# A change to a kernel

A Trainium2 kernel in raw Bass. Each change is traced through the code before it is run; then its result is given, and at the end why.

## The inputs

From the reference program:

~~~python
D_MODEL = 1024
BATCH = 1
SEQ = 512
DEPTH = 2
HEAD_DIM = 64
NSA_HEADS = 8
NSA_KV_GROUPS = 1
NSA_HPG = NSA_HEADS // NSA_KV_GROUPS
SB_HEADS = 4
SB_HEAD_DIM = 128
ROPE_THETA = 500000.0
ROT_DIM = HEAD_DIM // 4
CMP_BLOCK = 32
CMP_STRIDE = 16
CMP_HIDDEN = 256
SEL_BLOCK = 64
SEL_TOP_N = 8
WINDOW = 512
Q_BLOCK = 128
D_FF = 4 * D_MODEL
RMS_EPS = 1e-6
NSA_W = NSA_HEADS * HEAD_DIM
KV_W = NSA_KV_GROUPS * HEAD_DIM
SB_W = SB_HEADS * SB_HEAD_DIM
IN_W = NSA_W + 6 * KV_W + 3 * NSA_HEADS + 3 * SB_W + 2 * D_MODEL
GRID_W = 64
CTX_LEN = 256
N_MIXERS = 2
D_FF_2 = 4 * D_MODEL
N_MOD = 6
NORM_EPS = 1e-6
MLA_HEADS = 8
MLA_NOPE = 128
MLA_ROPE = 64
MLA_V = 128
MLA_Q_RANK = 384
MLA_KV_RANK = 256
ROPE_BASE = 10000.0
GLA_HEADS = 4
GLA_DK = D_MODEL // 2 // GLA_HEADS
GLA_DV = D_MODEL // GLA_HEADS
GLA_GATE_RANK = 16
GLA_TAU = 16.0
GLA_CHUNK = 64
_drawn_inputs = setup_inputs
def setup_inputs(seed=0):
    out = dict(first_inputs(seed))
    for name, value in second_inputs(seed + 1).items():
        if name != "x":
            out[name + "_2"] = value
    return out
def setup_inputs(seed=0):
    import zlib
    import numpy as np
    out = dict(_drawn_inputs(seed))
    spreads = {}
    factors = {'ctx_2': 2.671,
     'norm_g_2': 5.792,
     'mla_g_q_2': 8.0,
     'mla_g_kv_2': 8.0,
     'gla_b_gate_2': 6.349,
     'gla_g_o_2': 8.0}
    for name, (base, spread) in spreads.items():
        noise = np.random.default_rng([zlib.crc32(name.encode()), seed]).standard_normal(out[name].shape)
        drawn = base * np.exp(spread * noise) if base else spread * noise
        out[name] = jnp.asarray(drawn.astype(out[name].dtype))
    for name, factor in factors.items():
        out[name] = (out[name] * factor).astype(out[name].dtype)
    return out
~~~

## The kernel

This version passes the check below. Parts that the changes do not touch are left out, as marked.

~~~python
from contextlib import ExitStack, contextmanager
import numpy as np
import concourse.bass as bass
from concourse import mybir
F32 = mybir.dt.float32
F32R = mybir.dt.float32r
I32 = mybir.dt.int32
U32 = mybir.dt.uint32
ALU = mybir.AluOpType
ACT = mybir.ActivationFunctionType
AX_X = mybir.AxisListType.X
P = 128
D = 1024
KT = D // P
SEQ = 512
CTX = 256
TOK = SEQ + CTX
DEPTH = 2
UNIT = 2048
EPS = 1e-6
NEG = -1e30
HD = 64
HEADS = 8
SBH = 4
CMP_T, CMP_S = 32, 16
NC = (SEQ - CMP_T) // CMP_S + 1
# ... lines 27 to 76 left out
def axial_table():
    f = np.float32
    inv = (f(10000.0) ** (-np.arange(0, 32, 2, dtype=f) / f(32))).astype(f)
    tok = np.arange(SEQ)
# ... lines 81 to 84 left out
def inv_freq_column():
    inv = np.power(np.float32(500000.0), np.arange(8, dtype=np.float32) * np.float32(-2.0 / 16)).astype(np.float32)
# ... lines 87 to 90 left out
def load_unit(sp, k, n, src, width=UNIT, it=0, per=0):
    if n >= 2:
        sp.wait_ge(k.w_hi, n - 1 + per * it)
        sp.wait_ge(k.w_lo, n - 1 + per * it)
    sp.dma_start(k.raw[:, n % 2, 0:width], src).then_inc(k.w_loaded[n % 2], 16)
def split_hi(act, k, n, used=None, width=UNIT, it=0, per=0):
    act.wait_ge(k.w_loaded[n % 2], 16 * (n // 2 + 1) + 8 * per * it)
    if used is not None:
        act.wait_ge(*used)
    act.activation(k.whi[:, n % 2, 0:width], k.raw[:, n % 2, 0:width], ACT.Copy).then_inc(k.w_hi, 1)
def split_lo(dve, k, n, width=UNIT, it=0, per=0):
    dve.wait_ge(k.w_hi, n + 1 + per * it)
    dve.tensor_tensor(k.wlo[:, n % 2, 0:width], k.raw[:, n % 2, 0:width],
                      k.whi[:, n % 2, 0:width].bitcast(F32), ALU.subtract).then_inc(k.w_lo, 1)
def unit_ready(pe, k, n, it=0, per=0):
# ... lines 106 to 108 left out
        pe.matmul(out, whi, xhi, start=start, stop=False)
        pe.matmul(out, whi, xlo, start=False, stop=False)
    for out, (xhi, xlo) in zip(outs, xs):
        last = pe.matmul(out, wlo, xhi, start=False, stop=stop)
# ... lines 113 to 115 left out
def tile_out(k, slot, tok):
    base = slot * 512 * len(chunks(tok))
    return base, [k.ps[:, base + c0:base + c0 + w] for c0, w in chunks(tok)]
def dense_tile(pe, k, outs, w_tiles, x_hi, x_lo, tok, x_wait=None):
    for i, (whi, wlo) in enumerate(w_tiles):
        if x_wait is not None:
            x_wait(i)
        xs = [(x_hi[:, i, c0:c0 + w], x_lo[:, i, c0:c0 + w]) for c0, w in chunks(tok)]
        last = mm3(pe, outs, whi, wlo, xs, i == 0, i == len(w_tiles) - 1)
    return last
def unit_tiles(k, n, off, kt, cols, m):
    out = []
    for i in range(kt):
        a = off + i * cols + m * P
# ... lines 130 to 159 stand in the diff
        for c0, w in chunks(self.tok):
# ... lines 161 to 176 stand in the diff
        self.scaled, self.hi_done, self.lo_done = [k.sem(f"{name}_{s}") for s in ("scaled", "hi_done", "lo_done")]
    def dve(self, dve):
        k, n = self.k, self.norm
        kt = n.kt
        np_ = len(self.parts)
        def lo(t):
            dve.wait_ge(self.hi_done, np_ * (t + 1))
            for c0, w, scale, shift in self.parts:
                src = k.sqt[:, t % 2, c0:c0 + w]
                hi = self.hi[:, t, c0:c0 + w].bitcast(F32)
                dst = self.lo[:, t, c0:c0 + w]
                if shift is None:
                    dve.tensor_tensor(dst, src, hi, ALU.subtract).then_inc(self.lo_done, 1)
                else:
                    dve.scalar_tensor_tensor(dst, src, shift[:, t:t + 1], hi, ALU.add,
                                             ALU.subtract).then_inc(self.lo_done, 1)
        for t in range(kt):
            if t >= 2:
# ... lines 195 to 201 stand in the diff
        lo(kt - 1)
    def act(self, act):
        k, n = self.k, self.norm
        np_ = len(self.parts)
        for t in range(n.kt):
            act.wait_ge(self.scaled, np_ * (t + 1))
            for c0, w, scale, shift in self.parts:
                act.activation(self.hi[:, t, c0:c0 + w], k.sqt[:, t % 2, c0:c0 + w], ACT.Identity,
                               bias=0.0 if shift is None else shift[:, t:t + 1]).then_inc(self.hi_done, 1)
    def pe_wait(self, pe, t):
        pe.wait_ge(self.lo_done, len(self.parts) * (t + 1))
class Residual:
    def __init__(self, k, name, norm, x, parts):
        self.k, self.norm, self.x, self.parts = k, norm, x, parts
        self.scaled, self.even, self.odd = [k.sem(f"{name}_{s}") for s in ("scaled", "even", "odd")]
    def add(self, e, t, sem):
        n = self.norm
        e.wait_ge(self.scaled, len(self.parts) * (t + 1))
        e.tensor_tensor(self.x[:, t, 0:n.tok], self.x[:, t, 0:n.tok], n.src[:, t, 0:n.tok], ALU.add).then_inc(sem, 1)
    def dve(self, dve):
        n = self.norm
# ... lines 223 to 229 stand in the diff
        for t in range(1, self.norm.kt, 2):
# ... lines 231 to 242 stand in the diff
    for i in range(KT):
        x_wait(i)
        xs = [(k.hhi[:, i, c0:c0 + cw], k.hlo[:, i, c0:c0 + cw]) for c0, cw in chunks(tok)]
        for j in range(count):
# ... lines 247 to 249 left out
def stage_qkv(nc, k, b, stream, first_unit):
    norm = Norm(k, "n1", k.x, KT, SEQ, 5)
    normed = Normed(k, "h1", norm, k.hhi, k.hlo, [(0, SEQ, b.g[:, 0, :], None)])
    ready, taken = k.sem("qkv_ready"), k.sem("qkv_taken")
    ring, tiles = 4, 2 * UNITS_QKV - 4 + 2 * QT
    n0 = first_unit
    with nc.Block() as block:
        @block.sync
# ... lines 258 to 269 stand in the diff
            for u in range(1, UNITS_QKV):
                n = n0 + u
# ... lines 272 to 280 left out
                else:
                    for t in range(QT):
                        pe.wait_ge(taken, j - ring + 1)
                        out = k.ps[:, (j % ring) * 512:(j % ring) * 512 + 256]
                        for i in range(KT):
                            w = (k.whi[:, n % 2, i * 256:(i + 1) * 256], k.wlo[:, n % 2, i * 256:(i + 1) * 256])
                            last = mm3(pe, [out], k.hhi[:, i, t * P:(t + 1) * P], k.hlo[:, i, t * P:(t + 1) * P],
                                       [w], i == 0, i == KT - 1)
                        last.then_inc(ready, 1)
# ... lines 290 to 304 stand in the diff
                nonlocal j
                act.wait_ge(ready, j + 1)
                for i, (dst, rows, cols) in enumerate(pairs):
                    last = act.activation(dst, k.ps[rows, (j % ring) * 512 + cols.start:(j % ring) * 512 + cols.stop],
                                          ACT.Copy, scale=scale)
# ... lines 310 to 335 left out
def stage_rope(nc, k, b):
    turned, half1, half2, rotated = k.sem("rope_turned"), k.sem("rope_cos"), k.sem("rope_sin"), k.sem("rope_done")
    gated, flipped = k.sem("gate_sigmoid"), k.sem("value_flipped")
    srcs = [b.q[:, i, :] for i in range(4)] + [b.kk[:, i, :] for i in range(2)]
    dsts = [b.qr[:, i, :] for i in range(4)] + [b.kr[:, i, :] for i in range(2)]
    with nc.Block() as block:
        @block.tensor
        def _(pe):
            for i, src in enumerate(srcs):
                pe.matmul(k.ps[:, i * 512:(i + 1) * 512], k.c["rope_perm"], src, start=True, stop=True).then_inc(turned, 1)
            for t in range(QT):
                pe.transpose(k.ps[:, 3072 + t * P:3072 + (t + 1) * P], b.vv[:, t * P:(t + 1) * P], k.c["ident"]).then_inc(flipped, 1)
            pe.wait_ge(gated, 1)
            for t in range(QT):
                pe.transpose(k.ps[:, 3584 + t * 24:3584 + (t + 1) * 24], b.gate_t[0:24, t * P:(t + 1) * P],
                             k.c["ident"][0:24, 0:24]).then_inc(flipped, 1)
        @block.gpsimd
        def _(pool):
            for i, src in enumerate(srcs):
                if i >= 2:
                    pool.wait_ge(rotated, i - 1)
                pool.tensor_tensor(k.sqt[:, i % 2, 0:SEQ], src, b.cos, ALU.mult).then_inc(half1, 1)
        @block.vector
        def _(dve):
            for i, dst in enumerate(dsts):
                dve.wait_ge(turned, i + 1)
                if i:
                    dve.wait_ge(rotated, i)
                dve.tensor_tensor(k.acc[:, 0:SEQ], k.ps[:, i * 512:(i + 1) * 512], b.sin, ALU.mult).then_inc(half2, 1)
                dve.wait_ge(half2, i + 1)
                dve.wait_ge(half1, i + 1)
                dve.tensor_tensor(dst, k.acc[:, 0:SEQ], k.sqt[:, i % 2, 0:SEQ], ALU.add).then_inc(rotated, 1)
        @block.scalar
        def _(act):
            act.activation(b.gate_t[0:24, :], b.gate_t[0:24, :], ACT.Sigmoid).then_inc(gated, 1)
            act.wait_ge(flipped, QT)
            act.activation(b.v[:, :, :].rearrange("p a b -> p (a b)"), k.ps[:, 3072:3584], ACT.Copy)
            act.wait_ge(flipped, 2 * QT)
            act.activation(b.gate[:, :, :].rearrange("p a b -> p (a b)"), k.ps[:, 3584:3584 + 96], ACT.Copy)
def stage_compress(nc, k, b, stream, n0):
    added, made_hi, made_lo, zeroed = k.sem("cmp_pe_added"), k.sem("cmp_hi"), k.sem("cmp_lo"), k.sem("cmp_zeroed")
    hidden, gelu, outs_ready = k.sem("cmp_hidden"), k.sem("cmp_gelu"), k.sem("cmp_out")
    small = k.sem("cmp_small")
# ... lines 379 to 381 left out
        def _(sp):
            for c in range(2):
                for r in range(2 if c == 0 else 1):
                    sp.dma_start(b.w2[:, c, :, 64 * r:64 * r + 64],
                                 b.w2_src[c].rearrange("(h p) n -> p h n", p=P)).then_inc(small, 16)
                sp.dma_start(b.pe[:, c, :], b.pe_src[c]).then_inc(small, 16)
            for n in range(n0 + 2, n0 + UNITS_CMP + 2):
                load_unit(sp, k, n, stream(n))
# ... lines 390 to 503 left out
        def _(act):
            for t in range(QT):
                act.wait_ge(masked, t + 1)
                s = b.pc[:, t, :, 0:NC]
                act.activation(s, s, ACT.Exp, scale=HD ** -0.5).then_inc(expd, 1)
            for h in range(HEADS):
                act.wait_ge(flipped, h + 1)
                a = 2048 + (h % 4) * 512
                act.activation(b.pct[0:NC, h, :], k.ps[0:NC, a:a + 512], ACT.Copy).then_inc(copied, 1)
def stage_causal_attention(nc, k, b, ada):
# ... lines 514 to 521 left out
    with nc.Block() as block:
# ... lines 523 to 604 left out
        def _(dve):
            with dve.Fori(0, HEADS // 2) as it:
# ... lines 607 to 612 left out
                def top(u):
# ... lines 614 to 618 left out
                    diag = both[:, :, t * P:w]
# ... lines 620 to 623 left out
                def scale(u):
# ... lines 625 to 654 left out
        def _(act):
            with act.Fori(0, HEADS // 2) as it:
                def exps(u):
# ... lines 658 to 661 left out
                    for br in range(2):
                        a = (u % 2) * 1024 + br * 512
                        last = act.activation(b.p[:, u % 2, br, 0:w], k.ps[:, a:a + w], ACT.Exp,
                                              bias=b.sst[:, u % 2, 1, br:br + 1], scale=HD ** -0.5,
# ... lines 666 to 781 left out
def stage_merge(nc, k, b, stream, n0):
# ... lines 783 to 786 left out
    with nc.Block() as block:
        @block.sync
        def _(sp):
            with sp.Fori(0, TURNS) as it:
                for u in range(per):
                    load_unit(sp, k, n0 + u + 2, stream(n0 + u + 2 + per * it), it=it, per=per)
# ... lines 793 to 843 left out
        def _(dve):
            split_lo(dve, k, n0)
            split_lo(dve, k, n0 + 1)
            def turn(it, last_turn):
                for pr in range(PAIRS):
                    base = PAIRS * it + pr
                    for u in range(3):
                        if u == 2:
                            for m in range(2):
                                dve.wait_ge(s["ready"], 8 * base + 5 + m)
                                dve.wait_ge(s["taken_a"], 4 * base + 4)
                                dve.tensor_tensor(b.gt[:, m, :], k.ps[:, (4 + m) * 512:(5 + m) * 512], b.gt[:, m, :],
                                                  ALU.mult).then_inc(s["taken_v"], 1)
                            for m in range(2):
                                dve.wait_ge(s["ready"], 8 * base + 7 + m)
                                dve.wait_ge(s["taken_v"], 4 * base + 2)
                                dve.tensor_tensor(b.mt[:, m, :], k.ps[:, (6 + m) * 512:(7 + m) * 512], b.gt[:, 2 + m, :],
                                                  ALU.mult).then_inc(s["part"], 1)
# ... lines 862 to 878 left out
def stage_project(nc, k, name, stream, n0, xhi, xlo, y, tok, last_unit):
    ready, taken = k.sem(f"{name}_ready"), k.sem(f"{name}_taken")
    ring = 4
    with nc.Block() as block:
        @block.sync
        def _(sp):
            for n in range(n0 + 2, min(n0 + 4 + 2, last_unit)):
                load_unit(sp, k, n, stream(n))
        @block.tensor
        def _(pe):
            for j in range(KT):
                if j % 2 == 0:
                    unit_ready(pe, k, n0 + j // 2)
                if j >= ring:
                    pe.wait_ge(taken, j - ring + 1)
                _, outs = tile_out(k, j % ring, tok)
                last = dense_tile(pe, k, outs, unit_tiles(k, n0 + j // 2, 0, KT, 256, j % 2), xhi, xlo, tok)
                last.then_inc(ready, 1)
        @block.vector
        def _(dve):
            for u in range(4):
                split_lo(dve, k, n0 + u)
        @block.scalar
        def _(act):
            split_hi(act, k, n0)
            split_hi(act, k, n0 + 1)
            for j in range(KT):
                act.wait_ge(ready, j + 1)
                base, _ = tile_out(k, j % ring, tok)
                act.activation(y[:, j, 0:tok], k.ps[:, base:base + tok], ACT.Copy).then_inc(taken, 1)
                if j % 2 and j // 2 + 2 < 4:
                    split_hi(act, k, n0 + j // 2 + 2, (ready, j + 1))
    return n0 + 4
# ... lines 912 to 918 stand in the diff
    ring = 4
    T1, T2 = 4, KT
    last_u = n0 + UNITS_FF
    with nc.Block() as block:
        @block.sync
        def _(sp):
            with sp.Fori(0, FF_GROUPS - 1) as it:
                for u in range(4):
                    load_unit(sp, k, n0 + u + 2, stream(n0 + u + 2 + 4 * it), it=it, per=4)
            for n in range(last_u - 2, min(last_u + 2, last_unit)):
# ... lines 929 to 940 stand in the diff
                for j in range(2 if first else 0, T1 + T2):
                    u = j // 2 if j < T1 else 2 + (j - T1) // 4
# ... lines 943 to 959 left out
            group(0, True)
            with pe.Fori(1, FF_GROUPS) as it:
# ... lines 962 to 969 stand in the diff
                    act.wait_ge(s["squared"], T1 * it + j + 1)
                    act.activation(hid_hi[:, j, 0:tok], k.sqt[:, j % 2, 0:tok], ACT.Copy).then_inc(s["hid_hi"], 1)
                for j in range(T1):
# ... lines 973 to 976 left out
                    act.activation(k.sqt[:, j % 2, 0:tok], k.ps[:, base:base + tok], ACT.Relu).then_inc(s["relu"], 1)
# ... lines 978 to 984 left out
                group(it, False)
# ... lines 986 to 996 stand in the diff
                    dve.wait_ge(s["relu"], T1 * it + j + 1)
                    sq = k.sqt[:, j % 2, 0:tok]
                    dve.tensor_tensor(sq, sq, sq, ALU.mult).then_inc(s["squared"], 1)
                    dve.wait_ge(s["hid_hi"], T1 * it + j + 1)
                    dve.tensor_tensor(hid_lo[:, j, 0:tok], sq, hid_hi[:, j, 0:tok].bitcast(F32),
                                      ALU.subtract).then_inc(s["hid_lo"], 1)
                    if j % 2:
                        split_lo(dve, k, n0 + j // 2 + 2, it=it, per=4)
                for j in range(T2):
                    dve.wait_ge(s["ready"], (T1 + T2) * it + T1 + j + 1)
                    base, _ = tile_out(k, (T1 + j) % ring, tok)
                    src = k.ps[:, base:base + tok]
                    if first:
                        dve.tensor_copy(y[:, j, 0:tok], src).then_inc(s["added"], 1)
                    else:
                        dve.tensor_tensor(y[:, j, 0:tok], src, y[:, j, 0:tok], ALU.add).then_inc(s["added"], 1)
                    if j % 4 == 3 and not last_group:
                        split_lo(dve, k, n0 + 4 + j // 4, it=it, per=4)
# ... lines 1015 to 1019 left out
def stage_residual(nc, k, name, y, tok, post):
    norm = Norm(k, f"{name}_p", y, KT, tok, 5)
    res = Residual(k, f"{name}_r", norm, k.x, post)
# ... lines 1023 to 1035 stand in the diff
            res.pool(pool)
def stage_rope_tables(nc, k, b, positions, inv_freq):
    loaded, chain, sined = k.sem("rt_loaded"), k.sem("rt_chain"), k.sem("rt_sin")
# ... lines 1039 to 1042 left out
    with nc.Block() as block:
        @block.sync
        def _(sp):
            sp.dma_start(b.pos_i, positions.partition_broadcast(P)).then_inc(loaded, 16)
            sp.dma_start(b.inv, inv_freq).then_inc(loaded, 16)
# ... lines 1048 to 1070 left out
        def _(act):
            act.wait_ge(sined, 1)
            act.activation(b.sin, b.sin, ACT.Sin)
            act.activation(b.cos, b.cos, ACT.Sin)
# ... lines 1075 to 1077 left out
MLA_SCALE = float(192 ** -0.5)
def stage_modulation(nc, k, b, a, stream):
    loaded, biased, scales = k.sem("mod_loaded"), k.sem("mod_biased"), k.sem("mod_scales")
    with nc.Block() as block:
        @block.sync
        def _(sp):
            for dst, src in ((b.ada_b, a["ada_b"]), (b.g, a["norm_g2"]), (b.axial, a["axial"]), (b.g_q, a["g_q"]),
                             (b.g_kv, a["g_kv"]), (b.g_o, a["g_o"])):
                sp.dma_start(dst, src).then_inc(loaded, 16)
            load_unit(sp, k, 0, stream(0))
            load_unit(sp, k, 1, stream(1))
        @block.vector
        def _(dve):
# ... lines 1091 to 1094 left out
            for l in range(DEPTH):
                for j, (m, plus) in enumerate(((1, 1.0), (2, 0.0), (4, 1.0), (5, 0.0))):
                    g = b.g[:, l, j, :].unsqueeze(2).to_broadcast([P, KT, 2])
                    dve.scalar_tensor_tensor(b.sc[:, 4 * l + j, :, :], b.mod[:, 6 * l + m, :, :], plus, g, ALU.add,
                                             ALU.mult).then_inc(scales, 1)
            dve.wait_ge(scales, 4 * DEPTH)
def parts_of(b, layer, norm, tok, shift=None):
    out = []
    for v, (c0, w) in enumerate(((0, SEQ), (SEQ, CTX))):
        if c0 < tok:
            part = (c0, w, b.sc[:, 4 * layer + norm, :, v])
            out.append(part if shift is None else part + (b.mod[:, 6 * layer + shift, :, v],))
    return out
def stage_norm_dense(nc, k, name, stream, n0, n_units, width, cols, out, tok, parts):
    norm = Norm(k, f"{name}_n", k.x, KT, tok, 5)
    normed = Normed(k, f"{name}_h", norm, k.hhi, k.hlo, parts)
    ready, taken = k.sem(f"{name}_ready"), k.sem(f"{name}_taken")
    ring, per = 4, cols // P
    with nc.Block() as block:
        @block.sync
# ... lines 1115 to 1126 stand in the diff
                if j % per == 0:
                    unit_ready(pe, k, n0 + j // per)
                if j >= ring:
                    pe.wait_ge(taken, j - ring + 1)
                _, outs = tile_out(k, j % ring, tok)
                last = dense_tile(pe, k, outs, unit_tiles(k, n0 + j // per, 0, KT, cols, j % per), k.hhi, k.hlo, tok)
# ... lines 1133 to 1147 stand in the diff
                base, _ = tile_out(k, j % ring, tok)
                act.activation(out[:, j, 0:tok], k.ps[:, base:base + tok], ACT.Copy).then_inc(taken, 1)
                if j % per == per - 1 and j // per + 2 < n_units:
                    split_hi(act, k, n0 + j // per + 2, (ready, j + 1), width)
    return n0 + n_units
def stage_norm(nc, k, name, src, kt, hi, lo, scale):
    norm = Norm(k, f"{name}_n", src, kt, TOK, 5)
    normed = Normed(k, f"{name}_h", norm, hi, lo, [(0, TOK, scale, None)])
# ... lines 1156 to 1169 stand in the diff
    with nc.Block() as block:
        @block.tensor
        def _(pe):
            pe.matmul(k.ps[:, 0:SEQ], k.c["axial_perm"], src[:, 0:SEQ], start=True, stop=True).then_inc(turned, 1)
        @block.gpsimd
        def _(pool):
            pool.tensor_tensor(k.sqt[:, 0, 0:SEQ], src[:, 0:SEQ], b.axial[:, 0, :], ALU.mult).then_inc(half1, 1)
        @block.scalar
        def _(act):
            act.activation(b.krope[:, SEQ:TOK], src[:, SEQ:TOK], ACT.Copy)
        @block.vector
        def _(dve):
            dve.wait_ge(turned, 1)
            dve.tensor_tensor(k.acc[:, 0:SEQ], k.ps[:, 0:SEQ], b.axial[:, 1, :], ALU.mult).then_inc(half2, 1)
            dve.wait_ge(half2, 1)
            dve.wait_ge(half1, 1)
            dve.tensor_tensor(b.krope[:, 0:SEQ], k.acc[:, 0:SEQ], k.sqt[:, 0, 0:SEQ], ALU.add)
def stage_latent_attention(nc, k, b, stream, n0):
    names = ("projected", "taken_a", "taken_v", "raw", "turned", "half1", "half2", "rotated", "scored", "maxed",
             "expd", "scaled", "flipped", "copied_a", "copied_v", "summed", "hi_done", "lo_done", "chain")
    s = {n: k.sem(f"la_{n}") for n in names}
# ... lines 1191 to 1197 left out
    with nc.Block() as block:
        @block.sync
        def _(sp):
            with sp.Fori(0, MH // 2) as it:
                for hd in range(2):
                    load_unit(sp, k, n0 + hd + 2, stream(n0 + hd + 2 + 2 * it), it=it, per=2)
        def head(pe, hd, H, it):
# ... lines 1205 to 1237 left out
            def flips(u):
                _, w = keys(u)
                pe.wait_ge(s["scaled"], U * H + u + 1)
# ... lines 1241 to 1265 left out
        def _(pe):
            with pe.Fori(0, MH // 2) as it:
                for hd in range(2):
                    head(pe, hd, 2 * it + hd, it)
        @block.gpsimd
        def _(pool):
            with pool.Fori(0, MH) as H:
                pool.wait_ge(s["raw"], H + 1)
                pool.tensor_tensor(b.qcos, b.qraw, b.axial[:, 0, :], ALU.mult).then_inc(s["half1"], 1)
        def head_v(dve, hd, H, it, last_head):
# ... lines 1276 to 1296 left out
            def scale(u):
# ... lines 1298 to 1300 left out
                dve.tensor_scalar(b.p[:, u % 2, 0:w], b.p[:, u % 2, 0:w], b.st[:, u % 2, 3:4], None,
                                  ALU.mult).then_inc(s["scaled"], 1)
            def copy(u):
                if u < QT:
                    dve.wait_ge(s["flipped"], U * H + u + 1)
                    if u >= 2:
                        dve.wait_ge(s["summed"], U * H + u - 1)
# ... lines 1308 to 1322 left out
        def _(dve):
            split_lo(dve, k, n0, MLA_U)
            with dve.Fori(0, MH // 2 - 1) as it:
                for hd in range(2):
                    head_v(dve, hd, 2 * it + hd, it, False)
            for hd in range(2):
                head_v(dve, hd, MH - 2 + hd, MH // 2 - 1, hd == 1)
        def head_a(act, hd, H, it, last_head):
# ... lines 1331 to 1334 left out
            act.activation(b.qraw, k.ps[:, 1024:1536], ACT.Copy).then_inc(s["raw"], 1)
# ... lines 1336 to 1340 left out
            def exps(u):
# ... lines 1342 to 1346 left out
                act.activation(b.p[:, u % 2, 0:w], k.ps[:, base:base + w], ACT.Exp, bias=b.st[:, u % 2, 1:2],
                               scale=MLA_SCALE, accum_out=b.st[:, u % 2, 2:3]).then_inc(s["expd"], 1)
            def copy(u):
# ... lines 1350 to 1352 left out
                if u >= 2:
                    act.wait_ge(s["summed"], U * H + u - 1)
# ... lines 1355 to 1361 left out
            act.wait_ge(s["summed"], U * (H + 1))
            act.activation(k.hhi[:, H, :], k.ps[:, 3072:3072 + TOK], ACT.Copy).then_inc(s["hi_done"], 1)
        @block.scalar
        def _(act):
            split_hi(act, k, n0, width=MLA_U)
            with act.Fori(0, MH // 2 - 1) as it:
                for hd in range(2):
                    head_a(act, hd, 2 * it + hd, it, False)
            for hd in range(2):
                head_a(act, hd, MH - 2 + hd, MH // 2 - 1, hd == 1)
    return n0 + MH
def stage_gla_heads(nc, k, b, a, stream, n0):
    names = ("small", "zeroed", "projected", "taken_q", "taken_k", "taken_v", "taken_r", "gated", "biased", "absd",
             "exp1", "logd", "ends", "decays", "tilted", "tilted_p", "attended", "masked", "flipped", "turned",
             "state_f", "state_b", "updated_f", "updated_b", "summed", "o_out", "normed", "value", "hi_done",
             "lo_done", "ready", "added", "chain")
    s = {n: k.sem(f"gla_{n}") for n in names}
    NCH = TOK // CH
    LAT = SEQ // CH
    seqs = ([8, 9, 10, 11, 0, 1, 2, 3, 4, 5, 6, 7], [11, 10, 9, 8, 7, 6, 5, 4, 3, 2, 1, 0])
    upd = (s["updated_f"], s["updated_b"])
# ... lines 1383 to 1390 stand in the diff
    R_AT = [1536, 512]
    PS_A, PS_S, PS_O, PS_T = (0, 1024), (512, 1536), (2048, 2560), (2048, 3072)
    BIG = 3e38
    with nc.Block() as block:
        @block.sync
        def _(sp):
            with sp.Fori(0, GH) as it:
                sp.wait_ge(s["biased"], 2 * it)
                sp.dma_start(b.w2s, a["gla_w2"][it]).then_inc(s["small"], 16)
                sp.dma_start(b.bias, a["gla_b"][it]).then_inc(s["small"], 16)
                for u in range(4):
                    load_unit(sp, k, n0 + u + 2, stream(n0 + u + 2 + 4 * it), it=it, per=4)
        @block.tensor
        def _(pe):
            with pe.Fori(0, GH) as it:
                norm = b.o_norm.at(it)
# ... lines 1407 to 1468 left out
                for i in range(NCH):
                    if i == NCH - LAT:
                        pe.wait_ge(s["masked"], it + 1)
                        for vt in range(2):
                            for t in range(QT):
                                pe.matmul(k.ps[:, PS_O[vt] + t * P:PS_O[vt] + (t + 1) * P], b.v[:, t, vt * P:(vt + 1) * P],
                                          att[0][:, t * P:(t + 1) * P], start=t == 0, stop=False, skip_group_check=True)
                    if i < STEPS:
                        update(i)
# ... lines 1478 to 1484 stand in the diff
                        pe.wait_ge(s["added"], KT * it + m - 3)
# ... lines 1486 to 1490 left out
        def _(pool):
            pool.memset(b.y, 0.0).then_inc(s["zeroed"], 1)
            with pool.Fori(0, GH) as it:
                for d in range(2):
                    pool.wait_ge(s["decays"], 2 * it + d + 1)
                    pool.wait_ge(s["taken_k"], it + 1)
                    pool.tensor_tensor(tail[d], tail[d], b.k, ALU.mult).then_inc(s["tilted_p"], 1)
        def turn_v(dve, it, last_turn):
            norm = b.o_norm.at(it)
# ... lines 1500 to 1510 left out
            for d in range(2):
# ... lines 1512 to 1518 left out
                else:
                    link(dve.tensor_tensor(tail[1], cum[1], g[1], ALU.subtract))
                    dve.tensor_tensor(chunked(b.kt[:, 1, :]), total[:, 0:LAT].to_broadcast([P, LAT, CH]),
                                      chunked(tail[1][:, 0:SEQ]), ALU.subtract).then_inc(s["ends"], 1)
            split_lo(dve, k, n0 + 2, it=it, per=4)
            for d in range(2):
# ... lines 1525 to 1527 left out
                dve.tensor_tensor(b.qt[:, d, :], b.qt[:, d, :], b.q, ALU.mult).then_inc(s["tilted"], 1)
                dve.tensor_tensor(b.kt[:, d, :], b.kt[:, d, :], b.k[:, 0:SEQ], ALU.mult).then_inc(s["tilted"], 1)
# ... lines 1530 to 1534 left out
            dve.tensor_tensor(att[0], att[0], att[1], ALU.add).then_inc(s["masked"], 1)
            split_lo(dve, k, n0 + 3, it=it, per=4)
            for i in range(STEPS):
                for d in range(2):
# ... lines 1539 to 1541 left out
                    src = k.ps[:, PS_S[d]:PS_S[d] + 256]
                    if i == 0:
                        dve.tensor_copy(new, src).then_inc(upd[d], 1)
                    else:
# ... lines 1546 to 1554 stand in the diff
                dve.tensor_tensor(b.of[:, t, :], b.of[:, t, :], b.sr[:, t, :], ALU.mult).then_inc(s["value"], 1)
            for t in range(2):
                dve.wait_ge(s["hi_done"], 2 * it + t + 1)
                dve.tensor_tensor(b.o_lo[:, t, :], b.of[:, t, :], b.o_hi[:, t, :].bitcast(F32),
                                  ALU.subtract).then_inc(s["lo_done"], 1)
            if not last_turn:
                split_lo(dve, k, n0 + 4, it=it, per=4)
# ... lines 1562 to 1570 left out
        def _(dve):
            split_lo(dve, k, n0)
            split_lo(dve, k, n0 + 1)
            with dve.Fori(0, GH - 1) as it:
                turn_v(dve, it, False)
            turn_v(dve, GH - 1, True)
# ... lines 1577 to 1581 left out
        def turn_a(act, it, last_turn):
            norm = b.o_norm.at(it)
            P0 = TILES * it
            act.wait_ge(s["projected"], P0 + 1)
            act.activation(b.q, k.ps[:, 0:512], ACT.Copy, scale=float(P ** -0.5)).then_inc(s["taken_q"], 1)
# ... lines 1587 to 1589 left out
            for d in range(2):
                act.wait_ge(s["biased"], 2 * it + d + 1)
                act.activation(tail[d], g[d], ACT.Abs).then_inc(s["absd"], 1)
            for d in range(2):
                act.wait_ge(s["absd"], 2 * it + d + 1)
                act.activation(tail[d], tail[d], ACT.Exp, scale=-1.0).then_inc(s["exp1"], 1)
            for d in range(2):
                act.wait_ge(s["exp1"], 2 * it + d + 1)
                act.activation(tail[d], tail[d], ACT.Ln, bias=1.0).then_inc(s["logd"], 1)
            v_pair(act, 0, P0)
            for d in range(2):
# ... lines 1601 to 1603 left out
                src = cum[0][:, 0:SEQ] if d == 0 else b.kt[:, 1, :]
                act.activation(b.qt[:, d, :], src, ACT.Exp, scale=inv_tau)
                act.activation(tail[d], tail[d], ACT.Exp, scale=inv_tau)
                act.activation(b.kt[:, d, :], src, ACT.Exp, scale=-inv_tau).then_inc(s["decays"], 1)
# ... lines 1608 to 1617 left out
            if not last_turn:
                split_hi(act, k, n0 + 4, (s["projected"], P0 + 7), it=it, per=4)
# ... lines 1620 to 1626 stand in the diff
            if not last_turn:
                split_hi(act, k, n0 + 5, (s["ready"], KT * it + KT), it=it, per=4)
        @block.scalar
        def _(act):
            split_hi(act, k, n0)
            split_hi(act, k, n0 + 1)
            with act.Fori(0, GH - 1) as it:
                turn_a(act, it, False)
            turn_a(act, GH - 1, True)
    return n0 + U_GLA * GH
def second_block(nc, k, a):
    at = k.at
# ... lines 1639 to 1644 left out
    b.g_q, b.g_kv, b.g_o = at("g_q", [P, 3], F32, 113.25), at("g_kv", [P, 2], F32, 113.3125), at("g_o", [P, 2], F32, 113.375)
# ... lines 1646 to 1670 left out
    c.g_o = b.g_o
# ... lines 1672 to 1674 left out
    c.sr, c.ke, c.of = at("silu_r", [P, 2, SEQ], F32, 128), at("k_end", [P, 2, TOK], F32, 132), at("gla_o", [P, 2, SEQ], F32, 132)
    c.qt, c.kt = at("q_tilt", [P, 2, SEQ], F32, 138), at("k_tilt", [P, 2, SEQ], F32, 142)
# ... lines 1677 to 1679 left out
    c.w2s, c.bias, c.decay = at("gate2", [64, P], F32, 59.25), at("gate_bias", [P, 2], F32, 59.8125), at("decay", [P, 2, 12], F32, 59.875)
# ... lines 1681 to 1683 left out
    r_set = k.sem("reset_set")
    with nc.Block() as block:
        @block.vector
        def _(dve):
            dve.memset(c.reset, 1.0).then_inc(r_set, 1)
            dve.wait_ge(r_set, 1)
            dve.memset(c.reset.rearrange("p (c i) -> p c i", i=CH)[:, :, 0:1], 0.0)
# ... lines 1691 to 1734 left out
    k.whi = k.at(f"w_hi_{sec}", [P, 2, UNIT], F32R, kb)
    k.wlo = k.at(f"w_lo_{sec}", [P, 2, UNIT], F32R, kb + 16)
def first_block(nc, k, a):
    at = k.at
# ... lines 1739 to 1741 left out
    b.g, b.inv = at("norm_g1", [P, 4, KT], F32, 96), at("rope_inv", [P, 1], F32, 96.25)
# ... lines 1743 to 1755 left out
    b.pct = at("pct", [NCP, HEADS, SEQ], F32, 157)
    b.cst, b.sst = at("cst", [P, 4, HEADS], F32, 173), at("sst", [P, 2, 5, 2], F32, 173.5)
# ... lines 1758 to 1764 stand in the diff
    b.oshi, b.oslo = at("os_hi", [P, 4, SEQ], F32R, 175), at("os_lo", [P, 4, SEQ], F32R, 183)
    b.mhi, b.mlo = at("m_hi", [P, KT, SEQ], F32R, 129), at("m_lo", [P, KT, SEQ], F32R, 145)
# ... lines 1767 to 1769 left out
    with nc.Fori(0, DEPTH) as layer, k.sem_scope(*k.w_loaded, k.w_hi, k.w_lo):
        stream = lambda n: a["stream1"][layer, n]
        k.layer = layer
        g_loaded = k.sem("g_loaded")
        with nc.Block() as block:
            @block.sync
            def _(sp):
                sp.dma_start(b.g, a["norm_g"][layer]).then_inc(g_loaded, 16)
                sp.wait_ge(g_loaded, 16)
# ... lines 1779 to 1794 left out
def build(nc, a):
    with ExitStack() as es:
        k = Bag()
        k.scope = (es, [])
        def sem(name):
            stack, sems = k.scope
            sems.append(stack.enter_context(nc.semaphore(name)))
            return sems[-1]
# ... lines 1803 to 1810 left out
                    def _(sp):
                        for s in [*k.scope[1], *more]:
                            sp.sem_clear(s)
                k.scope = outer
        k.sem, k.sem_scope = sem, sem_scope
        k.w_loaded = [sem(f"w_loaded{i}") for i in range(2)]
        k.w_hi, k.w_lo = sem("w_hi"), sem("w_lo")
        k.ps = es.enter_context(nc.psum_tensor("ps", [P, 4096], F32))[:]
        origin = -(-nc.sbuf_base // 32) * 32
        def at(name, shape, dt, kb):
            return nc.alloc_sbuf_tensor_at(name, shape, dt, offset=origin + int(kb * 1024))[:]
        k.at = at
        consts = at("consts", [P, len(CONSTS) * P], F32, 0)
# ... lines 1824 to 1830 stand in the diff
        with nc.Block() as block:
            @block.sync
            def _(sp):
                sp.dma_start(k.x[:, :, 0:SEQ], a["x"]).then_inc(start, 16)
                sp.dma_start(k.x[:, :, SEQ:TOK], a["ctx"]).then_inc(start, 16)
                sp.dma_start(consts, a["consts"]).then_inc(start, 16)
                sp.dma_start(k.cv, a["cvec"]).then_inc(start, 16)
                sp.wait_ge(start, 64)
            @block.scalar
            def _(act):
                act.wait_ge(start, 64)
                act.activation(k.cv, k.cv, ACT.Silu)
# ... lines 1843 to 1846 left out
        stored = sem("stored")
        with nc.Block() as block:
            @block.sync
            def _(sp):
                sp.dma_start(a["out"], k.x[:, :, 0:SEQ]).then_inc(stored, 16)
                sp.wait_ge(stored, 16)
# ... lines 1853 to 1907 left out
~~~

## The check

Each version is built for the chip and then run in the instruction-level simulator with its race detector on. The run must end, and the outputs must be finite and agree with the reference within bounds. A version can fail by a data race, a semaphore race, a deadlock, NaN or inf, wrong values, a read of memory that it has not written, or a refusal by the build. The simulator fills memory that was never written with NaN and refuses most reads of bytes that still belong to an earlier tile.

## Change 1, to the kernel above

~~~diff
--- before.py
+++ after.py
@@ -130,30 +130,33 @@
         out.append((k.whi[:, n % 2, a:a + P], k.wlo[:, n % 2, a:a + P]))
     return out
 class Norm:
+    NAMES = ("squared", "summed", "root", "column", "inverse", "diag", "spread")
     def __init__(self, k, name, src, kt, tok, bank, it=0, sems=None):
         self.k, self.src, self.kt, self.tok, self.bank, self.it = k, src, kt, tok, bank, it
+        self.nt = tok // P
         self.name = name
-        self.squared, self.summed, self.root, self.inverse = sems or [
-            k.sem(f"{name}_{s}") for s in ("squared", "summed", "root", "inverse")]
-        self.sums = k.ps[:, bank * 512:bank * 512 + tok]
-        self.inv = k.inv[:, 0:tok]
+        self.sems = sems or [k.sem(f"{name}_{s}") for s in self.NAMES]
+        self.squared, self.summed, self.root, self.column, self.inverse, self.diag, self.spread = self.sems
+        self.sums = self.rb = k.ps[:, bank * 512:bank * 512 + tok]
+        self.stat = k.ps[:, 3584:3584 + self.nt]
     def at(self, it):
-        return Norm(self.k, self.name, self.src, self.kt, self.tok, self.bank, it,
-                    [self.squared, self.summed, self.root, self.inverse])
+        return Norm(self.k, self.name, self.src, self.kt, self.tok, self.bank, it, self.sems)
     def act_square(self, act, t):
         k, tok = self.k, self.tok
         if t >= 2:
             act.wait_ge(self.summed, t - 1 + self.kt * self.it)
         act.activation(k.sqt[:, t % 2, 0:tok], self.src[:, t, 0:tok], ACT.Square,
                        scale=float((self.kt * P) ** -0.5)).then_inc(self.squared, 1)
-    def act_squares(self, act, before=None):
+    def act_all(self, act, before=None):
         for t in range(self.kt):
             if before is not None:
                 before(act, t)
             self.act_square(act, t)
             if t == 0:
                 act.activation(self.k.tiny, self.k.c["ones"][:, 0:1], ACT.Sqrt)
-        self.act_root(act)
+        act.wait_ge(self.summed, self.kt * (self.it + 1))
+        act.activation(self.k.root[:, 0:self.tok], self.sums[0:1, :], ACT.Sqrt,
+                       bias=self.k.c["eps"][0:1, 0:1]).then_inc(self.root, 1)
     def pe_add(self, pe, t):
         k = self.k
         pe.wait_ge(self.squared, t + 1 + self.kt * self.it)
@@ -161,16 +164,28 @@
             last = pe.matmul(self.sums[:, c0:c0 + w], k.c["ones"], k.sqt[:, t % 2, c0:c0 + w],
                              start=t == 0, stop=t == self.kt - 1)
         last.then_inc(self.summed, 1)
-    def pe_sum(self, pe):
+    def pe_all(self, pe):
         for t in range(self.kt):
             self.pe_add(pe, t)
-    def act_root(self, act):
-        act.wait_ge(self.summed, self.kt * (self.it + 1))
-        act.activation(self.inv, self.sums, ACT.Sqrt, bias=self.k.c["eps"][:, 0:1]).then_inc(self.root, 1)
-    def dve_inverse(self, dve):
-        dve.wait_ge(self.root, 1 + self.it)
-        dve.reciprocal(self.inv, self.inv).then_inc(self.inverse, 1)
+        pe.wait_ge(self.root, 1 + self.it)
+        for j in range(self.nt):
+            last = pe.matmul(self.stat[:, j:j + 1], self.k.root[:, j * P:(j + 1) * P], self.k.c["ones"][0:1, 0:1],
+                             start=True, stop=True)
+        last.then_inc(self.column, 1)
+        for j in range(self.nt):
+            pe.wait_ge(self.diag, j + 1 + self.nt * self.it)
+            last = pe.matmul(self.rb[:, j * P:(j + 1) * P], self.k.c["ones"], self.k.diag[:, j * P:(j + 1) * P],
+                             start=True, stop=True)
+        last.then_inc(self.spread, 1)
+    def dve_all(self, dve):
+        k = self.k
+        dve.wait_ge(self.column, 1 + self.it)
+        dve.reciprocal(k.nst[:, 0:self.nt], self.stat).then_inc(self.inverse, 1)
         dve.wait_ge(self.inverse, 1 + self.it)
+        for j in range(self.nt):
+            dve.tensor_scalar(k.diag[:, j * P:(j + 1) * P], k.c["ident"], k.nst[:, j:j + 1], None,
+                              ALU.mult).then_inc(self.diag, 1)
+        dve.wait_ge(self.spread, 1 + self.it)
 class Normed:
     def __init__(self, k, name, norm, hi, lo, parts):
         self.k, self.norm, self.hi, self.lo, self.parts = k, norm, hi, lo, parts
@@ -195,7 +210,7 @@
                 dve.wait_ge(self.lo_done, np_ * (t - 1))
             for c0, w, scale, shift in self.parts:
                 dve.scalar_tensor_tensor(k.sqt[:, t % 2, c0:c0 + w], n.src[:, t, c0:c0 + w],
-                                         scale[:, t:t + 1], n.inv[:, c0:c0 + w], ALU.mult,
+                                         scale[:, t:t + 1], n.rb[:, c0:c0 + w], ALU.mult,
                                          ALU.mult).then_inc(self.scaled, 1)
             if t >= 1:
                 lo(t - 1)
@@ -223,7 +238,7 @@
         for t in range(n.kt):
             for c0, w, scale in self.parts:
                 dve.scalar_tensor_tensor(n.src[:, t, c0:c0 + w], n.src[:, t, c0:c0 + w], scale[:, t:t + 1],
-                                         n.inv[:, c0:c0 + w], ALU.mult, ALU.mult).then_inc(self.scaled, 1)
+                                         n.rb[:, c0:c0 + w], ALU.mult, ALU.mult).then_inc(self.scaled, 1)
             if t % 2:
                 self.add(dve, t - 1, self.even)
     def pool(self, pool):
@@ -231,12 +246,12 @@
             self.add(pool, t, self.odd)
     def wait(self, e, t):
         e.wait_ge(self.odd if t % 2 else self.even, t // 2 + 1)
-def split_first(pool, k, n, count=2, width=UNIT):
+def split_first(dve, k, n, count=2, width=UNIT):
     for m in range(n, n + count):
-        pool.wait_ge(k.w_loaded[m % 2], 16 * (m // 2 + 1))
-        if m > n:
-            pool.wait_ge(k.w_hi, m)
-        pool.tensor_copy(k.whi[:, m % 2, 0:width], k.raw[:, m % 2, 0:width]).then_inc(k.w_hi, 1)
+        dve.wait_ge(k.w_loaded[m % 2], 16 * (m // 2 + 1))
+        dve.tensor_copy(k.whi[:, m % 2, 0:width], k.raw[:, m % 2, 0:width]).then_inc(k.w_hi, 1)
+    for m in range(n, n + count):
+        split_lo(dve, k, m, width)
 def first_tiles(pe, k, n, cols, count, tok, x_wait, ready):
     outs = [tile_out(k, j, tok)[1] for j in range(count)]
     w = [unit_tiles(k, n, 0, KT, cols, j) for j in range(count)]
@@ -258,12 +273,9 @@
         def _(sp):
             for n in range(n0, n0 + UNITS_QKV + 2):
                 load_unit(sp, k, n, stream(n))
-        @block.gpsimd
-        def _(pool):
-            split_first(pool, k, n0)
         @block.tensor
         def _(pe):
-            norm.pe_sum(pe)
+            norm.pe_all(pe)
             unit_ready(pe, k, n0)
             first_tiles(pe, k, n0, 256, 2, SEQ, lambda i: normed.pe_wait(pe, i), ready)
             j = 2
@@ -290,15 +302,14 @@
                         j += 1
         @block.vector
         def _(dve):
-            split_lo(dve, k, n0)
-            split_lo(dve, k, n0 + 1)
-            norm.dve_inverse(dve)
+            split_first(dve, k, n0)
+            norm.dve_all(dve)
             normed.dve(dve)
             for u in range(2, UNITS_QKV):
                 split_lo(dve, k, n0 + u)
         @block.scalar
         def _(act):
-            norm.act_squares(act)
+            norm.act_all(act)
             normed.act(act)
             j = 0
             def out(pairs, scale=1.0):
@@ -912,7 +923,7 @@
 def stage_mlp(nc, k, name, stream, n0, y, hid_hi, hid_lo, tok, post, pre, last_unit):
     names = ("ready", "relu", "squared", "hid_hi", "hid_lo", "added")
     s = {n: k.sem(f"{name}_{n}") for n in names}
-    n_post = Norm(k, f"{name}_p", y, KT, tok, 5)
+    n_post = Norm(k, f"{name}_p", y, KT, tok, 1)
     res = Residual(k, f"{name}_r", n_post, k.x, post)
     n_pre = Norm(k, f"{name}_q", k.x, KT, tok, 5)
     normed = Normed(k, f"{name}_h", n_pre, k.hhi, k.hlo, pre)
@@ -929,12 +940,11 @@
                 load_unit(sp, k, n, stream(n))
         @block.gpsimd
         def _(pool):
-            split_first(pool, k, n0)
             res.pool(pool)
         @block.tensor
         def _(pe):
-            n_post.pe_sum(pe)
-            n_pre.pe_sum(pe)
+            n_post.pe_all(pe)
+            n_pre.pe_all(pe)
             unit_ready(pe, k, n0)
             first_tiles(pe, k, n0, 256, 2, tok, lambda i: normed.pe_wait(pe, i), s["ready"])
             def group(it, first):
@@ -962,8 +972,8 @@
                 group(it, False)
         @block.scalar
         def _(act):
-            n_post.act_squares(act)
-            n_pre.act_squares(act, res.wait)
+            n_post.act_all(act)
+            n_pre.act_all(act, res.wait)
             normed.act(act)
             def group(it, last_group):
                 def hidden_hi(j):
@@ -986,11 +996,10 @@
             group(FF_GROUPS - 1, True)
         @block.vector
         def _(dve):
-            split_lo(dve, k, n0)
-            split_lo(dve, k, n0 + 1)
-            n_post.dve_inverse(dve)
+            split_first(dve, k, n0)
+            n_post.dve_all(dve)
             res.dve(dve)
-            n_pre.dve_inverse(dve)
+            n_pre.dve_all(dve)
             normed.dve(dve)
             def group(it, first, last_group):
                 for j in range(T1):
@@ -1023,13 +1032,13 @@
     with nc.Block() as block:
         @block.tensor
         def _(pe):
-            norm.pe_sum(pe)
+            norm.pe_all(pe)
         @block.scalar
         def _(act):
-            norm.act_squares(act)
+            norm.act_all(act)
         @block.vector
         def _(dve):
-            norm.dve_inverse(dve)
+            norm.dve_all(dve)
             res.dve(dve)
         @block.gpsimd
         def _(pool):
@@ -1115,12 +1124,9 @@
         def _(sp):
             for n in range(n0 + 2, n0 + n_units + 2):
                 load_unit(sp, k, n, stream(n))
-        @block.gpsimd
-        def _(pool):
-            split_first(pool, k, n0, min(n_units, 2), width)
         @block.tensor
         def _(pe):
-            norm.pe_sum(pe)
+            norm.pe_all(pe)
             unit_ready(pe, k, n0)
             first_tiles(pe, k, n0, cols, per, tok, lambda i: normed.pe_wait(pe, i), ready)
             for j in range(per, n_units * per):
@@ -1133,15 +1139,14 @@
                 last.then_inc(ready, 1)
         @block.vector
         def _(dve):
-            for u in range(min(n_units, 2)):
-                split_lo(dve, k, n0 + u, width)
-            norm.dve_inverse(dve)
+            split_first(dve, k, n0, min(n_units, 2), width)
+            norm.dve_all(dve)
             normed.dve(dve)
             for u in range(2, n_units):
                 split_lo(dve, k, n0 + u, width)
         @block.scalar
         def _(act):
-            norm.act_squares(act)
+            norm.act_all(act)
             normed.act(act)
             for j in range(n_units * per):
                 act.wait_ge(ready, j + 1)
@@ -1156,14 +1161,14 @@
     with nc.Block() as block:
         @block.tensor
         def _(pe):
-            norm.pe_sum(pe)
+            norm.pe_all(pe)
         @block.vector
         def _(dve):
-            norm.dve_inverse(dve)
+            norm.dve_all(dve)
             normed.dve(dve)
         @block.scalar
         def _(act):
-            norm.act_squares(act)
+            norm.act_all(act)
             normed.act(act)
 def stage_key_rope(nc, k, b, src):
     turned, half1, half2 = k.sem("kr_turned"), k.sem("kr_cos"), k.sem("kr_sin")
@@ -1383,8 +1388,8 @@
     sta = (s["state_f"], s["state_b"])
     STEPS = NCH - 1
     inv_tau = 1.0 / 16.0
-    g, cum, tail = (k.acc, k.inv), (k.sqt[:, 0, :], k.sqt[:, 1, :]), (b.ke[:, 0, :], b.ke[:, 1, :])
-    att = (k.acc[:, 0:SEQ], k.inv[:, 0:SEQ])
+    g, cum, tail = (k.acc, k.diag), (k.sqt[:, 0, :], k.sqt[:, 1, :]), (b.ke[:, 0, :], b.ke[:, 1, :])
+    att = (k.acc[:, 0:SEQ], k.diag[:, 0:SEQ])
     chunked = lambda t: t.rearrange("p (c i) -> p c i", i=CH)
     TILES = 7
     V_AT = [512, 768, 0, 256, 1024, 1280]
@@ -1478,7 +1483,7 @@
                     if i >= NCH - LAT:
                         last = inter(i)
                 last.then_inc(s["summed"], 1)
-                norm.pe_sum(pe)
+                norm.pe_all(pe)
                 unit_ready(pe, k, n0 + 3, it, 4)
                 for m in range(KT):
                     if m >= 4:
@@ -1546,9 +1551,9 @@
                         dve.wait_ge(upd[d], STEPS * it + i)
                         dve.scalar_tensor_tensor(new, b.state[:, d, i % 2, :], b.decay[:, d, c:c + 1], src, ALU.mult,
                                                  ALU.add).then_inc(upd[d], 1)
-            norm.dve_inverse(dve)
+            norm.dve_all(dve)
             for t in range(2):
-                dve.scalar_tensor_tensor(b.of[:, t, :], b.of[:, t, :], b.g_o[:, t:t + 1], norm.inv, ALU.mult,
+                dve.scalar_tensor_tensor(b.of[:, t, :], b.of[:, t, :], b.g_o[:, t:t + 1], norm.rb, ALU.mult,
                                          ALU.mult).then_inc(s["normed"], 1)
             for t in range(2):
                 dve.wait_ge(s["normed"], 2 * it + t + 1)
@@ -1620,7 +1625,7 @@
             act.wait_ge(s["summed"], it + 1)
             act.activation(b.of[:, 0, :], k.ps[:, PS_O[0]:PS_O[0] + 512], ACT.Copy).then_inc(s["o_out"], 1)
             act.activation(b.of[:, 1, :], k.ps[:, PS_O[1]:PS_O[1] + 512], ACT.Copy).then_inc(s["o_out"], 1)
-            norm.act_squares(act, lambda e, t: e.wait_ge(s["o_out"], 2 * it + t + 1))
+            norm.act_all(act, lambda e, t: e.wait_ge(s["o_out"], 2 * it + t + 1))
             for t in range(2):
                 act.wait_ge(s["value"], 2 * it + t + 1)
                 act.activation(b.o_hi[:, t, :], b.of[:, t, :], ACT.Copy).then_inc(s["hi_done"], 1)
@@ -1758,7 +1763,7 @@
     b.pc = at("pc", [P, QT, HEADS, NCP], F32, 175)
     b.p, b.pt = at("p", [P, 2, 2, SEQ], F32, 175), at("pt", [P, 2, 2, SEQ], F32, 183)
     b.ada_raw, b.ada_row = at("ada_raw", [P, 2, UNIT], F32, 121), at("ada_row", [2, 2, 256], F32, 137)
-    b.qst, b.pcst = k.inv[:, 0:SEQ], at("pcst", [NC, 2, SEQ], F32, 47)
+    b.qst, b.pcst = k.diag[:, 0:SEQ], at("pcst", [NC, 2, SEQ], F32, 47)
     b.onhi, b.onlo = at("on_hi", [P, 4, SEQ], F32R, 191), at("on_lo", [P, 4, SEQ], F32R, 199)
     b.sp, b.tot, b.a = at("sp", [P, QT, SEQ], F32, 121), at("tot", [P, QT + 1, SEQ], F32, 129), at("sba", [P, QT, SEQ], F32, 139)
     b.kst, b.vst = at("kst", [P, SEQ], F32, 147), at("vst", [P, QT, P], F32, 149)
@@ -1824,7 +1829,8 @@
         k.c = {n: consts[:, i * P:(i + 1) * P] for i, n in enumerate(CONSTS)}
         k.x = at("x", [P, KT, TOK], F32, 7)
         k.raw = at("w_raw", [P, 2, UNIT], F32, 31)
-        k.sqt, k.acc, k.inv = at("sq", [P, 2, TOK], F32, 47), at("acc", [P, TOK], F32, 53), at("norm_inverse", [P, TOK], F32, 56)
+        k.sqt, k.acc, k.diag = at("sq", [P, 2, TOK], F32, 47), at("acc", [P, TOK], F32, 53), at("diag", [P, TOK], F32, 56)
+        k.nst, k.root = at("norm_stat", [P, 8], F32, 59), k.acc[0:1, :]
         k.tiny = at("tiny", [P, 1], F32, 207.75)
         k.cv, k.mod = at("cvec", [P, KT, 2], F32, 59.25), at("mod", [P, ADA_TURNS * KT * 2], F32, 207)
         start = sem("inputs_loaded")
~~~

### Trace

1. The hunks in order.
 - `Norm`: three more semaphores (`column`, `diag`, `spread`). `inv` in SBUF gives way to `rb`, which is the same PSUM range as `sums`, plus `stat` at columns 3584 on, bank 7.
 - `act_all` writes one row, `k.root`. `pe_all` adds the `stat` and `rb` matmuls. `dve_all` makes the reciprocal and the diagonal blocks.
 - `Normed` and `Residual` read `n.rb`.
 - `split_first` moves from Pool to DVE and takes in `split_lo`.
 - QKV, MLP, residual, norm-dense and norm stages call the new names. `n_post` moves to bank 1.
 - GLA: `g[1]` and `att[1]` become `k.diag`; `norm.rb` is read.
 - `b.qst` is renamed. `k.nst` sits at 59 KiB, and `k.root = k.acc[0:1, :]`.

2. Arithmetic of the new chain. `sums` has the mean square on every partition, because `ones` is the stationary operand. ACT reads row 0 and writes the root, [1, tok]. The matmul with lhsT [1,128] and rhs `ones[0:1,0:1]` gives out[m,0] = root[128j+m]. For tok 768, nt = 6 and columns 3584..3589 are written; for 512, four are. DVE takes reciprocals of exactly `nt` columns into `nst`, which is 8 wide. `diag` block j is ident times `nst[:, j]`. Then ones.T @ diag gives out[m,n] = nst[n,j] on all partitions. The index runs 128j+n, so the values match the old `inv`. This holds if "ones" holds 1.0; its contents are left out, but the old mean-square scaling of `(kt*P)**-0.5` before squaring requires exactly 1.0.

3. Operand legality. The new matmuls write PSUM in fp32, each inside one bank: the `rb` pieces of the printed norms are 128 wide from 2560 or 512, both bank starts, so the sixth at tok 768 covers 3200..3328. ACT reads a PSUM row and an SBUF bias, both from partition 0. The scalar-tensor-tensor forms now have `src` in SBUF and `rb` in PSUM. Does any have two PSUM tensors, which the Trainium skill's PSUM page says reads the second as zeros? The sources are `k.x`, `y`, `b.of`, and `src` in `stage_norm`, whose caller is left out; the printed ones are SBUF.

4. Written bits. Six `start=True` matmuls share bank 7, and four or six share the `rb` banks. Each start clears bits and not data, and none of these groups accumulates across instructions, so earlier columns keep their values.

5. Order of the chain in one norm, it = 0. PE finishes `summed` = kt; ACT waits kt, reads `sums`, incs `root`; PE waits 1 before touching `stat` or `rb`. So does PE overwrite `sums` under ACT's read? No: `pe.wait_ge(self.root, 1 + self.it)`. DVE waits `column`, reads bank 7, waits `inverse` before using `nst` as a pointer scalar, then incs `diag` nt times. PE waits j+1 for block j. DVE waits `spread` before reading `rb`, and the increment is on PE's last matmul; PE completes matmuls in order. On trip it = 3 in GLA (nt = 4) PE waits 13..16 and DVE has made 16 increments. No cycle appears.

6. `sqt` reuse. `Normed.dve` overwrites `sqt[0]` at once. The `spread` wait comes after every `pe_add` on PE, so those reads are over.

7. `rb` now lives in PSUM during scaling. Can PE write that bank meanwhile? In QKV, first tiles are banks 0 and 1. In norm-dense at 768, slots start at 0 and 1024, banks 0 to 3, provided `per` is at most 2; UNIT 2048 over KT = 8 allows 256 columns, so it is. Slot 2 at tok 768 covers 2048..2816 and does reach bank 5. It is issued only after `first_tiles`, which calls `x_wait(i)` for all eight i. `lo_done` for tile 7 comes after the last `rb` read on DVE, so the overlap is ordered.

8. MLP has two norms. While DVE scales `y` from `n_post.rb` (banks 1 and 2), PE may begin `n_pre` sums in banks 5 and 6; disjoint. First tiles then overwrite banks 0 to 3: they wait for `lo_done`, which DVE issues after `res.dve` ends. Shared `stat`: DVE's first reciprocal precedes its `diag` increments, which PE awaited. Shared `diag`: DVE waited `spread`. Shared `root`: ACT rewrites it after `n_pre.summed`, and PE read the old row in earlier matmuls. Pool's odd adds touch only SBUF.

9. `split_first` on DVE. For n0 = 0: wait w_loaded[0] ≥ 16, copy, w_hi 1; w_loaded[1] ≥ 16, copy, w_hi 2. `split_lo` waits 1 and 2. The removed `pool.wait_ge(k.w_hi, m)` ordered Pool's increments; DVE is a strict FIFO, so they stay in order. Can ACT's increment for unit n0+2 meet these? It waits on `ready` of tiles whose PE start needs both parts through `unit_ready`. Loads for n0 and n0+1 were issued by the preceding stage, or by QKV's own loop, and wait on earlier units only. With one unit, count is 1 and the width passes through as the fourth argument. No wait is orphaned.

10. `k.root` shares row 0 of `acc`, which GLA uses as `g[0]` and `att[0]`. Is `att[0]` still being read when ACT writes the root? PE's attention matmuls precede `last.then_inc(s["summed"], 1)`, ACT waits `s["summed"]` before copying `of`, and squares follow. DVE's own uses end before `masked`, which PE awaited. PE reads the root before `column`; next-turn writers of `g[0]` follow either DVE's wait or a later PE tile. `att[1]` in `k.diag` was consumed by the instruction that raises `masked`, which PE awaited, and DVE rewrites `k.diag` only after its wait on `column`, which PE raises later.

11. GLA PSUM. The `o_norm` bank is left out. If it is 5 it equals `PS_O[1]`, copied by ACT ahead of the squares. `PS_T[1]` from 3072 over 768 columns could reach bank 7, but those transposes feed the updates that precede `summed`. The output tiles need `o_hi` or `o_lo`; both follow both `normed` instructions on DVE. The exact waits of those tiles are in unprinted lines.

12. Space and counts. `diag` takes the old 56..59 KiB, `nst` 32 bytes at 59, below `cv`, `w2s` at 59.25. Another tile there would be in left-out lines. Each Norm takes three more semaphores. The printed scopes free them (`sem_scope`), but the full sum cannot be formed: GLA has 33, latent attention 19, an MLP now 26. Callers of `act_squares`, `pe_sum` or `k.inv` in left-out lines cannot be excluded either.

13. Weighing. No printed line yields a fault. The riskiest new access is DVE's read of `rb` in PSUM while PE goes on to tiles that reach bank 5; `x_wait(i)` over all eight tiles closes it. Residual risk lies in the semaphore count and the unprinted GLA banks. The forecast is a pass.

Verdict before the run: it passes the check (chance of passing: 80 in 100).

### Result

The version passed the check.

## Why change 1 passed

A near version failed with a data race:

~~~text
PsumBankConflict: PSUM bank conflict (core 0): PE WRITE(ps) and the earlier DVE READ(ps) both use PSUM bank 5, partitions 0-31, and nothing orders them: the earlier instruction is DVE instruction #471 and engine PE is only synchronized with DVE instructions through #466.
[cut]
~~~

From that version to this one:

~~~diff
--- before.py
+++ after.py
@@ -924,5 +924,5 @@
     names = ("ready", "relu", "squared", "hid_hi", "hid_lo", "added")
     s = {n: k.sem(f"{name}_{n}") for n in names}
-    n_post = Norm(k, f"{name}_p", y, KT, tok, 5)
+    n_post = Norm(k, f"{name}_p", y, KT, tok, 1)
     res = Residual(k, f"{name}_r", n_post, k.x, post)
     n_pre = Norm(k, f"{name}_q", k.x, KT, tok, 5)
~~~

The fragile place is `stage_mlp`, where two norms run back to back. The old `inv` was in SBUF; now `Residual.dve` reads `n.rb`, which is PSUM, for every tile t.

PE does not wait for those reads. After `n_post.pe_all(pe)` it enters `n_pre.pe_all(pe)`, whose first write waits only for `squared` ≥ 1. ACT gives that after `res.wait` sees `even` ≥ 1, and DVE raises `even` once tiles 0 and 1 are scaled. Tiles 2 to 7 still have to read `rb`.

`n_post = Norm(k, f"{name}_p", y, KT, tok, 1)` keeps this right. At tok 768 `n_post` uses columns 512 to 1279 (banks 1 and 2), while `n_pre` uses 2560 to 3327 (banks 5 and 6). `first_tiles` later writes banks 0 to 3, but `normed.pe_wait` needs `lo_done`, which DVE raises only after `res.dve`.

The near version differs only in that argument, 5. Its message names a PE write and an earlier DVE read of bank 5, with PE synchronized through #466 and the read at #471. That read is likely a later scaling from `n_post.rb`, and the write likely an `n_pre` sum. The code gives the missing order. The Trainium skill's PSUM page gives the rule: two engines may not use one bank and quadrant at once.

On a chip. No chip run of this version is shown, and a pass in the simulator leaves that open.

The trace in hindsight. The forecast was right. Step 8 decided it: "PE may begin `n_pre` sums in banks 5 and 6; disjoint" is exactly what the near version breaks. Step 13 ranks the later tiles that reach bank 5 as the riskiest access, while the near run shows the pair of norms was the closer danger; the closure it quotes still holds. The semaphore counts of step 12 (33, 19, 26) recount correctly. The pass settles for the simulator the doubts of step 12 on the semaphore total, the tiles near 59 KiB and leftover callers, and those of step 11 on the GLA banks. Steps 3, 10, 11 and 12 rest partly on left-out lines, and step 2 infers the contents of `ones`.

To carry over. When a value shared by many later reads moves from SBUF to the PSUM range where it was summed, check every following user of that bank, a second norm included, for a wait that covers the last read and not only the first ones.
